# A change to a kernel

A Trainium2 kernel in Tile. Each change is traced through the code before it is run; then its result is given, and at the end why.

## The inputs

From the reference program:

~~~python
D_MODEL = 1024
BATCH = 1
SEQ = 2048
DEPTH = 1
GLA_HEADS = 4
GLA_DK = 64
GLA_DV = 128
GLA_QK_WIDTH = GLA_HEADS * GLA_DK
GLA_WIDTH = GLA_HEADS * GLA_DV
GATE_RANK = 16
GATE_NORMALIZER = 16.0
CHUNK = 64
CONV_WIDTH = D_MODEL // 2
CONV_GROUPS = 8
CONV_K = 3
MIX_WIDTH = GLA_WIDTH + CONV_WIDTH
D_FF = int(math.ceil(8 * D_MODEL / 3 / 256) * 256)
NORM_EPS = 1e-6
COL_Q = GLA_QK_WIDTH
COL_K = GLA_QK_WIDTH
COL_V = GLA_WIDTH
COL_G = GLA_WIDTH
COL_A = GATE_RANK
COL_CB = CONV_WIDTH
COL_CC = CONV_WIDTH
COL_CH = CONV_WIDTH
IN_COLS = COL_Q + COL_K + COL_V + COL_G + COL_A + COL_CB + COL_CC + COL_CH
kernel_name = "hymba_gla_shortconv_block"
_drawn_inputs = setup_inputs
def setup_inputs(seed: int = 0) -> dict:
    key = jax.random.key(seed)
    ks = jax.random.split(key, 16)
    f32 = jnp.float32
    n = lambda k, shape, scale: (jax.random.normal(k, shape, f32) * scale)
    return {
        "x": n(ks[0], (BATCH, SEQ, D_MODEL), 1.0),
        "norm1_g": 1.0 + n(ks[1], (DEPTH, D_MODEL), 0.02),
        "w_in": n(ks[2], (DEPTH, D_MODEL, IN_COLS), D_MODEL ** -0.5),
        "w_gate_up": n(ks[3], (DEPTH, GATE_RANK, GLA_QK_WIDTH), GATE_RANK ** -0.5),
        "b_gate": n(ks[4], (DEPTH, GLA_QK_WIDTH), 0.01),
        "gla_norm_g": 1.0 + n(ks[5], (DEPTH, GLA_DV), 0.02),
        "conv_w": n(ks[6], (DEPTH, CONV_K, CONV_WIDTH), CONV_K ** -0.5),
        "w_out": n(ks[7], (DEPTH, MIX_WIDTH, D_MODEL), MIX_WIDTH ** -0.5),
        "norm2_g": 1.0 + n(ks[8], (DEPTH, D_MODEL), 0.02),
        "w_ffn_gate": n(ks[9], (DEPTH, D_MODEL, D_FF), D_MODEL ** -0.5),
        "w_ffn_up": n(ks[10], (DEPTH, D_MODEL, D_FF), D_MODEL ** -0.5),
        "w_ffn_down": n(ks[11], (DEPTH, D_FF, D_MODEL), D_FF ** -0.5),
        "norm_f_g": 1.0 + n(ks[12], (D_MODEL,), 0.02),
    }
def setup_inputs(seed=0):
    import zlib
    import numpy as np
    out = dict(_drawn_inputs(seed))
    spreads = {}
    factors = {'b_gate': 8.0, 'gla_norm_g': 6.834, 'norm2_g': 4.98, 'norm_f_g': 2.887}
    for name, (base, spread) in spreads.items():
        noise = np.random.default_rng([zlib.crc32(name.encode()), seed]).standard_normal(out[name].shape)
        drawn = base * np.exp(spread * noise) if base else spread * noise
        out[name] = __import__('jax').numpy.asarray(drawn.astype(out[name].dtype))
    for name, factor in factors.items():
        out[name] = (out[name] * factor).astype(out[name].dtype)
    return out
~~~

## The kernel

This version passes the check below. Parts that the changes do not touch are left out, as marked.

~~~python
from contextlib import ExitStack, contextmanager
from collections import deque
from functools import partial
from itertools import chain
import concourse.bass as bass
import concourse.tile as tile
from concourse import mybir
from concourse._compat import with_exitstack
from concourse.masks import make_identity
F32 = mybir.dt.float32
F32R = mybir.dt.float32r
U32 = mybir.dt.uint32
# ... lines 13 to 17 left out
P = 128
D = 1024
SEQ = 2048
PB = 512
NB = SEQ // PB
KD = D // P
PT = PB // P
# ... lines 25 to 28 left out
LAST_GROUP = GROUPS[-1]
EARLY = 7
EPS = 1e-6
# ... lines 32 to 37 left out
C_G1, C_G2, C_GF, C_BG, C_GN, C_CW = 0, 8, 16, 24, 26, 27
N_SMALL = 39
@with_exitstack
def tile_hymba_block(ctx, tc, x, xt, win, wa, wgu, wout, wffn, wdown, wdown_first, small, out):
    nc = tc.nc
    act, dve, pool, pe = nc.scalar, nc.vector, nc.gpsimd, nc.tensor
    def pool_of(name, bufs, **kw):
        return ctx.enter_context(tc.tile_pool(name=name, bufs=bufs, **kw))
    const = pool_of("const", 1)
    opp = pool_of("opp", 28)
    rawp = pool_of("rawp", 2)
    wqp = pool_of("wqp", 4)
    tp = pool_of("tp", 9)
    tiny = pool_of("tiny", 2)
# ... lines 52 to 54 left out
    mixer = mixing.enter_context(tc.tile_pool(name="mixer", bufs=1))
    mtiny = mixing.enter_context(tc.tile_pool(name="mtiny", bufs=2))
    bx = [mixing.enter_context(tc.tile_pool(name="bx", bufs=11)), None]
    ident = const.tile([P, P], F32, name="ident")
    make_identity(nc, ident)
    ones = const.tile([P, P], F32, name="ones")
# ... lines 61 to 73 left out
    wa_sb = mixer.tile([P, 23 * 32], F32R, name="wa_sb")
# ... lines 75 to 87 left out
    s_kq, s_d, s_v, s_g = scratch("sk", 4), scratch("sd", 2), scratch("sv", 4), scratch("sg", 4)
# ... lines 89 to 99 left out
        for half in range(2)
# ... lines 101 to 108 left out
    def col(c):
        return sml[:, c : c + 1]
    def bank(name="mm"):
        return ps.tile([P, PB], F32, name=name, tag="mm")
    def tt(name):
        return tp.tile([P, PB], F32, name=name, tag="t")
    def bt(name, shape=(P, PB)):
        return bx[0].tile(list(shape), F32, name=name, tag="b")
    def load(dst, src):
        return nc.sync.dma_start(dst, src)
    def store(dst, src):
        return nc.sync.dma_start(dst, src)
# ... lines 121 to 124 left out
    def behind(marks):
        with ExitStack() as stack:
            for m in marks:
                stack.enter_context(tc.issue_after(m.ins))
            yield
    tails, late, ordered = {}, [], []
    def queued(eng, issue):
        with behind([tails[eng]] if eng in tails else []):
            tails[eng] = issue()
        return tails[eng]
    def catch_up():
        while late:
            last_lo[:] = [queued(dve, late.pop(0))]
    def split_in_order(src, hi, lo, gain=None):
        scale = 1.0 if gain is None else gain
        last_hi[:] = [queued(act, lambda: act.activation(hi, src, AF.Copy, scale=scale))]
        catch_up()
        top = hi.bitcast(F32)
        if gain is None:
            late.append(lambda: dve.tensor_tensor(lo, src, top, ALU.subtract))
        else:
            late.append(
                lambda: dve.scalar_tensor_tensor(lo, src, gain, top, ALU.mult, ALU.subtract)
            )
    def split(src, hi, lo):
        if ordered:
            return split_in_order(src, hi, lo)
        last_hi[:] = [act.activation(hi, src, AF.Copy)]
        last_lo[:] = [dve.tensor_tensor(lo, src, hi.bitcast(F32), ALU.subtract)]
        return last_lo[0]
# ... lines 155 to 163 left out
    def column_rstd(ssq, n, rb=None):
        rb = ssq if rb is None else rb
        tot = bank("tot")
        pe.matmul(tot[:], ones[:], ssq[:], start=True, stop=True)
        finish_rstd(rb, tot, n)
        return rb
    def position_rstd(n, *sums, into=()):
        s, rb = bank("rs"), bank("rb_ps")
        tot, v, l = [s[:, i * PT : (i + 1) * PT] for i in range(3)]
        y = tiny.tile([P, PT], F32, name="py", tag="py")[:]
        for t in range(PT):
# ... lines 175 to 179 left out
        dve.tensor_scalar(v, tot, 1.0 / n, EPS, ALU.mult, ALU.add)
        rsqrt_by_exponent(v, l, y)
        rep = bt("rep", (P, PT, P))
        last_rep[:] = [
            dve.tensor_copy(rep[:], y.rearrange("p (t c) -> p t c", c=1).to_broadcast([P, PT, P]))
        ]
        for dst in (rb, *into):
            for t in range(PT):
                pe.transpose(dst[:, t * P : (t + 1) * P], rep[:, t, :], ident[:])
        return rb
    def rsqrt_by_exponent(v, l, y):
        li = l.bitcast(I32)
        dve.tensor_scalar(li, v.bitcast(I32), 1, None, ALU.arith_shift_right)
        dve.tensor_scalar(y.bitcast(I32), li, -1, 0x5F3759DF, ALU.mult, ALU.add)
        for _ in range(3):
            dve.tensor_tensor(l, v, y, ALU.mult)
            dve.scalar_tensor_tensor(l, l, -0.5, y, ALU.mult, ALU.mult)
            dve.scalar_tensor_tensor(y, l, 1.5, y, ALU.add, ALU.mult)
    last_rep = []
    def finish_rstd(v, tot, n, rb=None):
        l, y0 = bt("l"), bt("y0")
        act.activation(l[:], tot[:], AF.Ln, bias=eps[:], scale=1.0 / n)
        act.activation(y0[:], l[:], AF.Exp, scale=-0.5)
        dve.tensor_scalar(v[:], tot[:], 1.0 / n, EPS, ALU.mult, ALU.add)
        newton((v if rb is None else rb)[:], v[:], l[:], y0[:])
    background = []
    pace, ahead, hurry = [0], [], []
    def step():
        while background:
            try:
                next(background[0])
                return
            except StopIteration:
                background.pop(0)
    def tick():
        pace[0] += 1
        if pace[0] % 2 == 0 or hurry:
            step()
        elif ahead and pace[0] % 4 == 1:
            next(ahead[0], None)
    def in_turn(one, *others):
        for other in others:
            for _ in other:
                yield
                if next(one, True) is None:
                    yield
        yield from one
# ... lines 227 to 235 stand in the diff
    def split_op(src):
        o = opp.tile([P, 2, PB], F32R, name="op", tag="op")
        split(src, o[:, 0, :], o[:, 1, :])
        return o
    def no_operands():
        return {b: [] for _, b in PRODUCTS}
    def combine(src, g, rb, put):
        order = [kj for k in range(4) for kj in ((k, 0), (k, 1), (k + 4, 1), (k + 4, 0))]
        ahead = deque()
        def fetch():
            if order:
                k, j = order.pop(0)
                h = bt("h")
                load(h[:], src(k, j))
                ahead.append((k, j, h))
        def quad():
            k, j, h = ahead.popleft()
            fetch()
            return scaled(col(g + k), rb[j], h)
        fetch()
        fetch()
        for k in range(4):
            b11 = quad()
            put("B11", k, b11)
            yield
            b12, t1 = quad(), bt("t1")
            pool.tensor_tensor(t1[:], b12[:], b11[:], ALU.subtract)
            put("T1", k, t1)
            yield
            b22 = quad()
            pool.tensor_tensor(t1[:], b22[:], t1[:], ALU.subtract)
            put("T2", k, t1)
            yield
            pool.tensor_tensor(b12[:], b22[:], b12[:], ALU.subtract)
            put("T3", k, b12)
            yield
            b21 = quad()
            put("B21", k, b21)
            yield
            pool.tensor_tensor(t1[:], b21[:], t1[:], ALU.subtract)
            put("T4", k, t1)
            yield
            put("B22", k, b22)
            yield
    halves = []
    def weight_quarter(src):
# ... lines 282 to 284 left out
        else:
            h = wqp.tile([P, 2, PB], F32R, name="wq", tag="wq")
            if n == PB // 2:
                halves.append(h[:, :, n:])
            h = h[:, :, 0:n]
        split(src, h[:, 0, :], h[:, 1, :])
        catch_up()
        return h
    def raw_weights(src):
        n = src.shape[-1]
        raw = rawp.tile([P, 4 * PB], F32, name="raw", tag="raw")[:, 0 : 4 * n]
        raw = raw.rearrange("p (a n) -> p a n", a=4)
        raw_loads.append(load(raw, src))
        return raw
    def unit_weights(src, raw=None, between=()):
        raw = raw_weights(src) if raw is None else raw
        between = iter(between)
        def others():
            for job in next(between, ()):
                job()
        n = src.shape[-1]
# ... lines 306 to 314 stand in the diff
        others()
        w["A12"] = weight_quarter(a12)
# ... lines 317 to 323 stand in the diff
        others()
        halves.clear()
        return w
    def product_step(o, w, op, k, first):
        n = len(op)
        c = slice(k * P, (k + 1) * P)
        wh, wl = w[:, 0, c], w[:, 1, c]
        xh, xl = op[k][:, 0, :], op[k][:, 1, :]
        pe.matmul(o[:], wh, xh, start=first and k == 0, stop=False, skip_group_check=True)
        pe.matmul(o[:], wh, xl, start=False, stop=False, skip_group_check=True)
        return pe.matmul(o[:], wl, xh, start=False, stop=k == n - 1, skip_group_check=True)
    def unit(src, ops, into=None, onto=None, raw=None, between=()):
        w = unit_weights(src, raw, between)
        if ordered:
            catch_up()
            ordered.clear()
        unit_splits[:] = last_hi + last_lo
        with behind(unit_splits):
            for y, o in unsplit:
                split(y[:], o[:, 0, :], o[:, 1, :])
        unsplit.clear()
        def mul(i, o=None):
            first = o is None
            o = bank() if first else o
            n, m = PRODUCTS[i]
            for k in range(len(ops[m])):
                product_step(o, w[n], ops[m], k, first)
            tick()
            return o
        def plus(t, o):
            dve.tensor_tensor(t[:], o[:], t[:], ALU.add)
            return t
        def copied(name, o, at):
            if onto is not None:
                return plus(onto[at], o)
            t = tt(name) if into is None else into[at]
            last_out[:] = [act.activation(t[:], o[:], AF.Copy)]
# ... lines 361 to 373 left out
        if into is not None or onto is not None:
            copied("c21", oa, (1, 0))
        return [(0, 0, c11, False), (1, 1, c22, False), (0, 1, c12, False), (1, 0, oa, True)]
    def settled(c, in_psum):
        if not in_psum:
            return c
        s = tt("c11")
        act.activation(s[:], c[:], AF.Copy)
        return s
    last_silu = []
    def silu(c, in_psum):
        s = tt("sg") if in_psum else c
        last_silu[:] = [act.activation(s[:], c[:], AF.Silu)]
        return s
    def row_stats(b):
        ssq = mtiny.tile([P, PT, 2], F32, name="ssq", tag="ssq")
        def fetch(t):
            xs = [bt("xn") for _ in range(2)]
            for e, xn in enumerate(xs):
                r0 = b * PB + t * P
                load(xn[:], x[r0 : r0 + P, e * PB : (e + 1) * PB])
            return xs
        nxt = fetch(0)
        yield
        for t in range(PT):
            xs = nxt
            if t + 1 < PT:
                nxt = fetch(t + 1)
            with behind(last_out or unit_splits):
                for e, xn in enumerate(xs):
                    act.activation(xn[:], xn[:], AF.Square, accum_out=ssq[:, t, e : e + 1])
# ... lines 405 to 493 stand in the diff
            return v, l, y
        def spread(v, l, y):
            for f in (
                lambda: dve.tensor_tensor(l[:], y[:], y[:], ALU.mult),
                lambda: dve.scalar_tensor_tensor(l[:], l[:], -0.5, v[:], ALU.mult, ALU.mult),
                lambda: dve.scalar_tensor_tensor(v[:], l[:], 1.5, y[:], ALU.add, ALU.mult),
            ):
                queued(dve, f)
            rep = bt("rep", (P, PT, P))
            for t in range(PT):
                queued(
                    dve,
                    lambda: dve.tensor_copy(
                        rep[:, t, :], v[:, t : t + 1].to_broadcast([P, P])
                    ),
                )
            return rep
        def turn(rep, mark):
            rb = bank("rb_ps")
            with behind([mark]):
# ... lines 514 to 652 stand in the diff
        return y
    def gate_weights():
        raw = bt("wa", (P, KD, 32))
        load(raw[:], wa)
        top = wa_sb[:, 0 : 12 * 32].rearrange("p (k e c) -> p k e c", e=6, c=16)
        low = wa_sb[:, 12 * 32 : 20 * 32].rearrange("p (k e c) -> p k e c", e=4, c=16)
        r0, r1 = raw[:, 0:4, 0:16], raw[:, 4:8, 0:16]
        with behind(unit_splits):
            split(r0, top[:, :, 2, :], top[:, :, 3, :])
            split(r0, top[:, :, 4, :], top[:, :, 5, :])
            split(r1, low[:, :, 2, :], low[:, :, 3, :])
        yield
    def h1_ahead():
        def put(n, k, h):
            if n in WHOLE:
                store(s_h1[n][k][:], h[:])
                return
            hi, lo = [bx[0].tile([P, PB], F32R, name=e, tag="b") for e in ("hi", "lo")]
            split(h[:], hi[:], lo[:])
# ... lines 672 to 679 stand in the diff
        for _, n in PRODUCTS:
            ops[n] = [(load_whole if n in WHOLE else load_pair)(p) for p in src[n]]
        return ops
    def load_whole(src):
        o = opp.tile([P, 2, PB], F32R, name="op", tag="op")
        load(o[:, 1, :].bitcast(F32), src[:])
        split(o[:, 1, :].bitcast(F32), o[:, 0, :], o[:, 1, :])
        return o
    def load_pair(src):
        o = opp.tile([P, 2, PB], F32R, name="op", tag="op")
        load(o[:].bitcast(F32), src[:])
        return o
    def second_factor():
        low = slice(64, 96)
        factor = carry.rearrange("p h c -> p (h c)")
        with tc.issue_after(last_hi[0].ins):
            act.activation(wgu_sb[:], factor[0:96, 0:256], AF.Copy)
        dve.tensor_tensor(
# ... lines 698 to 715 stand in the diff
        for j in range(2):
            stack = bx[0].tile([96, PB], F32R, name="a_sb", tag="b")
            r, low = [slice(32 * n, 32 * n + 32) for n in (j, 1 - j)]
            act.activation(stack[r, :], a[r, :], AF.Copy)
            act.activation(stack[64:96, :], a[r, :], AF.Copy)
            dve.tensor_tensor(stack[low, :], a[r, :], stack[r, :].bitcast(F32), ALU.subtract)
            stacks.append(stack)
        yield
        for j in range(2):
            small = decays[2 * half + j] = [
                mtiny.tile([P, 2, PT], F32, name=n, tag=n, bufs=4) for n in ("em", "dn", "el")
            ]
            for i in range(2):
                z = bank("z")
                pe.matmul(
                    z[:], wgu_sb[:, i * P : (i + 1) * P], stacks[j][:], start=True, stop=True
                )
                forget_gate(2 * half + j, i, z, *small)
                yield
    def forget_gate(b, i, z, em, dn, el):
        bg = col(C_BG + i)
        t1, t2 = bt("g1"), bt("g2")
        act.activation(t1[:], z[:], AF.Abs, bias=bg)
        dve.tensor_scalar(t2[:], z[:], bg, 0.0, ALU.add, ALU.min)
        act.activation(t1[:], t1[:], AF.Exp, scale=-1.0)
        act.activation(t1[:], t1[:], AF.Ln, bias=one_t)
        dve.tensor_tensor(t2[:], t2[:], t1[:], ALU.subtract)
        for t in range(PT):
            s = slice(t * P, (t + 1) * P)
            dve.tensor_tensor_scan(t1[:, s], ones[:], t2[:, s], 0.0, ALU.mult, ALU.add)
# ... lines 746 to 748 left out
        dve.tensor_tensor(dd, bs, bs[:, :, 63:64].to_broadcast([P, PT, P]), ALU.subtract)
        act.activation(el[:, i, :], dd[:, :, P - 1], AF.Exp, scale=1.0 / 16.0)
        dve.tensor_tensor(dn[:, i, :], em[:, i, :], el[:, i, :], ALU.mult)
        store(s_d[b][i][:], t2[:])
    def in_proj(half, ops, raw=None, between=()):
        def units():
            if half == 0:
                yield unit(win[2], ops, raw=raw, between=between)
            for u in range(0 if half else 3, 12):
                yield unit(win[u], ops)
        units = units()
        for dst, i0 in ((s_kq, 0), (s_kq, 2), (s_v, 0), (s_v, 2)):
            if half == 0 and dst is s_kq:
                continue
            for r, j, c, p in next(units):
                store(dst[2 * half + j][i0 + r][:], settled(c, p)[:])
        for i0 in (0, 2):
            for r, j, c, p in next(units):
                store(s_g[2 * half + j][i0 + r][:], silu(c, p)[:])
        background.append(gla_half(half))
        for i0 in (0, 2):
            cc = {(r, j): settled(c, p) for r, j, c, p in next(units)}
            ch = {(r, j): c for r, j, c, _ in next(units)}
            for r in range(2):
                i = i0 + r
                left = halo[:, i, :]
                for j in range(2):
                    s = tp.tile([P, PB + 2], F32, name="u", tag="t")
                    dve.tensor_tensor(s[:, 2:], ch[r, j][:], cc[r, j][:], ALU.mult)
                    act.activation(s[:, 0:2], left, AF.Copy)
# ... lines 779 to 787 left out
            for r, j, c, _ in next(units):
# ... lines 789 to 792 left out
                dst = s_mix[2 * half + j][i0 + r]
# ... lines 794 to 817 left out
    done = set()
# ... lines 819 to 821 left out
        for dst, src in ((kq, s_kq[b]), (e[:, 2:4, :], s_d[b]), (vt, s_v[b]), (g, s_g[b])):
# ... lines 823 to 854 left out
    def gla_outputs(b, t, kq, kt, v, g):
        first = b == 0 and t == 0
        _, dn, el = decays[b]
# ... lines 858 to 862 left out
        if b < NB - 1 or t < PT - 1:
# ... lines 864 to 870 left out
            for i in range(2):
                last = el[:, i, t : t + 1]
# ... lines 873 to 880 left out
        ssq, l, y0 = [mtiny.tile([P, HEADS], F32, name=n, tag=n) for n in ("hsq", "hl", "hy")]
# ... lines 882 to 898 left out
    def plain_weights(src, n):
        raw = rawp.tile([P, 4, PB], F32, name="raw", tag="raw")
# ... lines 901 to 916 left out
    def out_proj(half, ops, ahead=None, rest=None):
        ssq = []
        ws = chain.from_iterable(plain_weights(wout[u], 4) for u in range(4))
        for d0 in range(0, KD, 2):
# ... lines 921 to 942 left out
            if d0 == 0:
                ssq += [
                    tiny.tile([P, PB], F32, name=f"ssx{j}", tag=f"ssx{j}", bufs=1)
# ... lines 946 to 955 left out
    def h2_first(ssq, ops):
        for _ in range(6):
            yield
        rb = []
        for j in range(2):
            rb.append(tiny.tile([P, PB], F32, name="rb2", tag="rb"))
# ... lines 962 to 978 left out
        for _ in range(4):
# ... lines 980 to 993 left out
        rb = []
# ... lines 995 to 1005 left out
        ops, loads = no_operands(), raw_loads[-2]
        for _, n in PRODUCTS:
# ... lines 1008 to 1012 left out
    def ffn_up(half, ops):
        for m in range(NF // 2):
# ... lines 1015 to 1019 left out
            b11, b12, b21, b22 = [sg[r, j] for r in range(2) for j in range(2)]
# ... lines 1021 to 1042 left out
    def ffn_down(half):
# ... lines 1044 to 1046 left out
        for u, m0 in enumerate(GROUPS):
            ms = range(m0, m0 + (3 if u else 2))
            last = m0 == LAST_GROUP
            if last:
                drain_background()
            raw = None
            if u:
                raw = raw_weights(wdown[4 * u - 4])
# ... lines 1055 to 1058 left out
            if last and half:
                begun = set()
                ssq = [
                    tiny.tile([P, PB], F32, name=f"ssx{j}", tag=f"ssx{j}", bufs=1) for j in range(2)
# ... lines 1063 to 1100 left out
            ssq = tiny.tile([P, PB], F32, name="ssx0", tag="ssx0", bufs=1)
# ... lines 1102 to 1114 left out
    def last_unit(src, ops, b12, y, ssq):
        raw = raw_weights(src)
# ... lines 1117 to 1127 left out
        def factors(j):
            v, y0 = [tiny.tile([P, PT], F32, name="py", tag="py") for _ in range(2)]
            l = totals[j][:, PT : 2 * PT]
            dve.tensor_scalar(v[:], totals[j][:, 0:PT], 1.0 / D, EPS, ALU.mult, ALU.add)
            rsqrt(v[:], v[:], l, y0[:])
            rep = bt("rep", (P, PT, P))
            c = v.rearrange("p (t c) -> p t c", c=1)
            last_rep[:] = [dve.tensor_copy(rep[:], c.to_broadcast([P, PT, P]))]
            return rep
        def spread(j, rep):
            rb = bank("rb_ps")
            for t in range(PT):
                turned = pe.transpose(rb[:, t * P : (t + 1) * P], rep[:, t, :], ident[:])
            act.activation(ssq[j][:], rb[:], AF.Copy)
            return rb, turned
        def scale(j, d, rb):
            eng, by = (dve, rb) if rb is not None else (pool, ssq[j])
            eng.tensor_tensor(y[d, j], y[d, j], by[:], ALU.mult)
            store(out[2 + j, :, d, :], y[d, j])
        for d in range(KD - 2):
# ... lines 1148 to 1152 left out
        for j in range(2):
            for r in range(2):
                o = bank()
                for i in range(2):
                    with ExitStack() as stack:
                        if j or r or i:
                            stack.enter_context(tc.issue_after(done.ins))
                        if j and r and i:
                            rb, done = spread(0, rep)
                            add_up(1, ssq[1], True)
                            stack.enter_context(tc.issue_after(done.ins))
                        for k in range(len(b12)):
                            done = product_step(o, w[2 * r + i], columns[j][i], k, i == 0)
# ... lines 1166 to 1170 left out
                yy = y[KD - 2 + r, j]
                added = dve.tensor_tensor(yy, o[:], yy, ALU.add)
                q[j] = tt("q")
                with tc.issue_after(tables.ins):
                    act.activation(q[j][:], yy, AF.Square)
                gain(KD - 2 + r, j)
                if not r:
                    pool.tensor_tensor(ssq[j][:], ssq[j][:], q[j][:], ALU.add)
                if j and not r:
                    add_up(0, ssq[0], True)
                    add_up(0, q[0], False)
                    rep = factors(0)
        for d in (4, 7):
            with tc.issue_after(added.ins):
                scale(0, d, rb)
        add_up(1, q[1], False)
        rep = factors(1)
        rb1, _ = spread(1, rep)
# ... lines 1189 to 1201 stand in the diff
    drain_background(lambda: len(background) < 2)
    ops = load_pairs(s_h1)
    background.append(gate(1, ops))
    in_proj(1, ops)
    drain_background(lambda: (1, PT - 1) in done)
    ssq = out_proj(0, build_mix(0))
    drain_background(lambda: (3, PT - 1) in done)
    h2 = no_operands()
    ssq = out_proj(1, build_mix(1), h2_first(ssq, h2), h2_rest(h2))
    ahead.append(h2_ahead(ssq))
    mixing.close()
    bx[:] = [
        ctx.enter_context(tc.tile_pool(name=n, bufs=bufs, reuse_waits="tile"))
        for n, bufs in (("fx", 11), ("fo", 3))
    ]
    for half in range(2):
        ffn_up(half, load_h2() if half else h2)
        ffn_down(half)
    drain_background()
    for _ in ahead[0]:
        pass
_INS = ["x", "xt", "win", "wa", "wgu", "wout", "wffn", "wdown", "wdown_first", "small"]
_OUTS = [((NB, P, KD, PB), "float32")]
def _layout(i):
# ... lines 1226 to 1237 left out
    win = [unit(w, s, s + P) for s in (k, q, v, v + 256, g, g + 256)]
    for i0 in (0, 256):
        win += [unit(w, s + i0, s + i0 + P) for s in (cc, ch, cb)]
    wa = np.zeros((P, KD, 32), w.dtype)
    wa[:, :, :16] = w[:, a : a + 16].reshape(KD, P, 16).transpose(1, 0, 2)
# ... lines 1243 to 1248 left out
    def stream(m, n, group):
        t = np.stack([tiles(m, d * P) for d in range(KD)])
        t = t.reshape(KD // group, group, -1, P, P).transpose(0, 2, 1, 3, 4).reshape(n, 16, P, P)
        return t.transpose(0, 2, 1, 3).reshape(n, P, 4, PB)
    wd = np.asarray(i["w_ffn_down"])[0]
    def down(m0, n):
        us = []
        for d0 in range(0, KD, 2):
            t0, t1 = [tiles(wd, (d0 + e) * P)[2 * m0 : 2 * (m0 + n)] for e in range(2)]
            us.append(np.stack([t0[0::2], t0[1::2], t1[1::2], t1[0::2]]))
# ... lines 1259 to 1281 left out
def kernel(**inputs):
# ... lines 1283 to 1289 left out
    arrays, args = {}, []
    for name in _INS:
        a = given[name]
        arrays[f"in_{name}_dram"] = a
        args.append(
            nc.dram_tensor(
# ... lines 1296 to 1298 left out
    for i, (shape, dtype) in enumerate(_OUTS):
        dt = _mybir.dt.from_np(_np.dtype(dtype))
        args.append(nc.dram_tensor(f"out_{i}_dram", shape, dt, kind="ExternalOutput").ap())
# ... lines 1302 to 1306 left out
~~~

## The check

Each version is built for the chip and then run in the instruction-level simulator with its race detector on. The run must end, and the outputs must be finite and agree with the reference within bounds. A version can fail by a data race, a semaphore race, a deadlock, NaN or inf, wrong values, a read of memory that it has not written, or a refusal by the build. The simulator fills memory that was never written with NaN and refuses most reads of bytes that still belong to an earlier tile. Tile gives a tile its slot at its first write; tiles of one tag take their slots in the order in which the code first writes them, while other ready work may be reordered; a deadlock over slots is found when the kernel is built.

## Change 1, to the kernel above

~~~diff
--- before.py
+++ after.py
@@ -227,9 +227,6 @@
     def unhurried():
         hurry.clear()
         yield
-    def pause(n):
-        for _ in range(n):
-            yield
     def drain_background(until=lambda: False):
         while background and not until():
             step()
@@ -306,9 +303,14 @@
         a11, a12, a22, a21 = [raw[:, i, :] for i in range(4)]
         s1 = rawp.tile([P, PB], F32, name="s1", tag="s1", bufs=1)[:, 0:n]
         w = {"A11": weight_quarter(a11)}
-        pool.tensor_tensor(s1, a21, a22, ALU.add)
-        pool.tensor_tensor(a21, a11, a21, ALU.subtract)
-        pool.tensor_tensor(a11, s1, a11, ALU.subtract)
+        def mix(*args):
+            if ordered:
+                queued(dve, lambda: dve.tensor_tensor(*args))
+            else:
+                pool.tensor_tensor(*args)
+        mix(s1, a21, a22, ALU.add)
+        mix(a21, a11, a21, ALU.subtract)
+        mix(a11, s1, a11, ALU.subtract)
         w["S1"] = weight_quarter(s1)
         others()
         w["S2"] = weight_quarter(a11)
@@ -317,7 +319,7 @@
         others()
         w["S3"] = weight_quarter(a21)
         others()
-        pool.tensor_tensor(a12, a12, a11, ALU.subtract)
+        mix(a12, a12, a11, ALU.subtract)
         w["S4"] = weight_quarter(a12)
         others()
         w["A22"] = weight_quarter(a22)
@@ -405,89 +407,105 @@
             yield
         dve.tensor_tensor(ssq[:, :, 0], ssq[:, :, 0], ssq[:, :, 1], ALU.add)
         squares[b] = ssq
-    def rows_rstd(ssq):
+    def rows_rstd(ssq, rb):
         v, l, y = [mtiny.tile([P, PT], F32, name=n, tag=n) for n in ("msq", "rl", "ry")]
         dve.tensor_scalar(v[:], ssq, 1.0 / D, EPS, ALU.mult, ALU.add)
         rsqrt_by_exponent(v[:], l[:], y[:])
-        rb_ps, rep = bank("rb_ps"), bt("rep", (P, PT, P))
+        rep = bt("rep", (P, PT, P))
         for t in range(PT):
             dve.tensor_copy(rep[:, t, :], y[:, t : t + 1].to_broadcast([P, P]))
-            pe.transpose(rb_ps[:, t * P : (t + 1) * P], rep[:, t, :], ident[:])
-        return rb_ps
+        yield
+        rb.append(bank("rb_ps"))
+        for t in range(PT):
+            pe.transpose(rb[0][:, t * P : (t + 1) * P], rep[:, t, :], ident[:])
+        yield
     rbs, squares = {}, {}
     def opening():
-        w_raw = rawp.tile([P, 4, PB], F32, name="raw", tag="raw")
-        h, raw_op, rows, w = {}, {}, {}, {}
-        for j in range(2):
-            for k in range(KD):
-                if j:
-                    h[k, j] = bt("h")
-                elif k < 4:
-                    h[k, j] = tiny.tile(
-                        [P, PB], F32, name="h", tag=("ssx0", "ssx1", "rb", "rb")[k],
-                        bufs=1 if k < 2 else 2,
-                    )
-                else:
-                    h[k, j] = tt("h")
+        rows, h, x_op, w, o, xts = {}, {}, {}, {}, {}, {}
+        raw = [rawp.tile([P, 4, PB], F32, name="raw", tag="raw") for _ in range(2)]
+        q = tt("q")
+        def fetch_w(u, i):
+            load(raw[u][:, i, :], win[u][:, i, :])
         def fetch_x(k, j):
             load(h[k, j][:], xt[j, :, k, :])
-        def fetch_w(i):
-            load(w_raw[:, i, :], win[0][:, i, :])
-        def fetch_rows(b, t):
-            rows[b, t] = opp.tile([P, 2 * PB], F32, name="xr", tag="op")
+        for b in range(2):
+            squares[b] = mtiny.tile([P, PT, 2], F32, name="ssq", tag="ssq")
+            for t in range(PT):
+                rows[b, t] = opp.tile([P, 2 * PB], F32, name="xr", tag="op")
+        for k in range(4):
+            h[k, 0] = tiny.tile(
+                [P, PB], F32, name="h", tag=("ssx0", "ssx1", "rb", "rb")[k], bufs=1 if k < 2 else 2
+            )
+            h[k + 4, 0] = tt("h")
+        for k in range(KD):
+            h[k, 1] = bt("h")
+        def fetch_rows(b, t, c=None):
+            f = slice(0, 2 * PB) if c is None else slice(c * PB, (c + 1) * PB)
             r0 = b * PB + t * P
-            load(rows[b, t][:], x[r0 : r0 + P, :])
-        warm = bank("warm")
-        for _ in range(12):
-            pe.matmul(warm[:, 0:P], ones[:], ones[:], start=True, stop=True)
-        fetch_w(0)
-        fetch_x(0, 0)
-        fetch_w(3)
-        for k in (1, 2, 3):
-            fetch_x(k, 0)
-        fetch_w(1)
-        fetch_x(4, 0)
-        fetch_w(2)
-        fetch_x(5, 0)
-        for t in (0, 1):
-            fetch_rows(0, t)
-        for k in (6, 7):
-            fetch_x(k, 0)
-        for t in (2, 3):
-            fetch_rows(0, t)
+            load(rows[b, t][:, f], x[r0 : r0 + P, f])
+        for t in range(PT):
+            fetch_rows(0, t, 0)
+        fetch_w(0, 0)
+        fetch_w(0, 3)
+        for t in range(PT):
+            fetch_rows(0, t, 1)
+        fetch_w(0, 1)
+        fetch_w(0, 2)
+        fetch_w(1, 0)
+        fetch_rows(1, 0)
+        fetch_rows(1, 1)
+        fetch_w(1, 1)
+        fetch_rows(1, 2)
+        fetch_rows(1, 3)
+        fetch_w(1, 3)
+        fetch_w(1, 2)
         for k in range(KD):
             fetch_x(k, 1)
-        raw = raw_weights(win[1])
-        for t in range(PT):
-            fetch_rows(1, t)
-        raw2 = raw_weights(win[2])
+        for k in range(4):
+            fetch_x(k, 0)
         for i in range(6):
             load(
                 carry[16 * i : 16 * i + 16, 0:2, :],
                 wgu[0:16, :].rearrange("p (h c) -> p h c", c=P),
             )
+        gates = gate_weights()
         ordered.append(True)
-        def weight(n, src):
-            w[n] = wqp.tile([P, 2, PB], F32R, name="wq", tag="wq")
-            split(src, w[n][:, 0, :], w[n][:, 1, :])
-        def operand(k, j):
-            x = raw_op[k, j] = opp.tile([P, 2, PB], F32R, name="op", tag="op")
-            split_in_order(h[k, j][:], x[:, 0, :], x[:, 1, :], col(C_G1 + k))
-        def square(b, t):
-            if b not in squares:
-                squares[b] = mtiny.tile([P, PT, 2], F32, name="ssq", tag="ssq")
-            r = rows[b, t][:]
+        def weight(u, n):
+            i = ("A11", "A12", "A22", "A21").index(n)
+            if u:
+                w[u, n] = opp.tile([P, 2, PB], F32R, name="wq", tag="op")
+            else:
+                w[u, n] = wqp.tile([P, 2, PB], F32R, name="wq", tag="wq")
+            split(raw[u][:, i, :], w[u, n][:, 0, :], w[u, n][:, 1, :])
+        def turned(c):
+            for k in range(4 * c, 4 * c + 4):
+                xts[k] = bank("xt")
+            for t in range(PT):
+                for k in range(4):
+                    pe.transpose(
+                        xts[4 * c + k][:, t * P : (t + 1) * P],
+                        rows[0, t][:, (4 * c + k) * P : (4 * c + k + 1) * P], ident[:],
+                    )
+        def taken(k):
+            x_op[k] = opp.tile([P, 2, PB], F32R, name="op", tag="op")
+            split_in_order(xts[k][:], x_op[k][:, 0, :], x_op[k][:, 1, :], col(C_G1 + k))
+        def square(b, t, c):
+            f = slice(c * PB, (c + 1) * PB) if b == 0 else slice(0, 2 * PB)
+            r, s = rows[b, t][:, f], squares[b][:, t, c : c + 1]
             queued(
                 act,
-                lambda: act.activation(
-                    r, r, AF.Square, accum_out=squares[b][:, t, 0:1]
-                ),
+                lambda: act.activation(q[:] if b == 0 else r, r, AF.Square, accum_out=s),
             )
-        def first_estimate(b):
+        def estimate(b):
             v, l, y = [mtiny.tile([P, PT], F32, name=n, tag=n) for n in ("msq", "rl", "ry")]
-            ssq = squares[b][:, :, 0]
+            s = squares[b]
+            if b == 0:
+                queued(
+                    dve, lambda: dve.tensor_tensor(s[:, :, 0], s[:, :, 0], s[:, :, 1], ALU.add)
+                )
             queued(
-                dve, lambda: dve.tensor_scalar(v[:], ssq, 1.0 / D, EPS, ALU.mult, ALU.add)
+                dve,
+                lambda: dve.tensor_scalar(v[:], s[:, :, 0], 1.0 / D, EPS, ALU.mult, ALU.add),
             )
             queued(act, lambda: act.activation(l[:], v[:], AF.Ln))
             queued(act, lambda: act.activation(y[:], l[:], AF.Exp, scale=-0.5))
@@ -514,139 +532,153 @@
                 for t in range(PT):
                     done = pe.transpose(rb[:, t * P : (t + 1) * P], rep[:, t, :], ident[:])
             return rb, done
-        def keep(b, rb):
-            rbs[b] = bt("rb")
-            queued(act, lambda: act.activation(rbs[b][:], rb[:], AF.Copy))
-        def normed(k, j):
+        def normed(k, j, rb):
             y = h[k, j][:]
+            src = xts[k][:] if (k, j) in in_psum else y
             queued(
                 dve,
                 lambda: dve.scalar_tensor_tensor(
-                    y, y, col(C_G1 + k), rbs[j][:], ALU.mult, ALU.mult
+                    y, src, col(C_G1 + k), rb[:], ALU.mult, ALU.mult
                 ),
             )
-        def out(o, dst, j):
-            c = tt("c")
-            queued(dve, lambda: dve.tensor_tensor(c[:], o[:], rbs[j][:], ALU.mult))
-            store(dst[:], c[:])
-        def difference(y, a, b):
-            queued(dve, lambda: dve.tensor_tensor(y[:], a[:], b[:], ALU.subtract))
         ops = no_operands()
         def final(n, k, y):
-            o = opp.tile([P, 2, PB], F32R, name="op", tag="op")
-            ops[n].append(o)
-            split(y[:], o[:, 0, :], o[:, 1, :])
+            p = opp.tile([P, 2, PB], F32R, name="op", tag="op")
+            ops.setdefault(n, []).append(p)
+            split(y[:], p[:, 0, :], p[:, 1, :])
+        def difference(n, k):
+            y, a, b = {
+                "T1": (h[k, 0], h[k, 1], h[k, 0]), "T2": (h[k, 0], h[k + 4, 1], h[k, 0]),
+                "T3": (h[k, 1], h[k + 4, 1], h[k, 1]), "T4": (h[k, 0], h[k + 4, 0], h[k, 0]),
+            }[n]
+            queued(dve, lambda: dve.tensor_tensor(y[:], a[:], b[:], ALU.subtract))
+            final(n, k, y)
         def made(n):
             for k in range(4):
-                b11, b12, b21, b22 = h[k, 0], h[k, 1], h[k + 4, 0], h[k + 4, 1]
-                y, a, b = {
-                    "B11": (b11, None, None), "B21": (b21, None, None), "B22": (b22, None, None),
-                    "T1": (b11, b12, b11), "T2": (b11, b22, b11), "T3": (b12, b22, b12),
-                    "T4": (b11, b21, b11),
-                }[n]
-                if a is not None:
-                    difference(y, a, b)
-                final(n, k, y)
-        o = {(u, r, j): None for u in range(2) for j in range(2) for r in range(2)}
-        def step3(acc, q, k, x, first, last):
+                difference(n, k)
+        def step3(acc, wq, k, p, first, last):
             c = slice(k % 4 * P, (k % 4 + 1) * P)
-            pe.matmul(acc[:], q[:, 0, c], x[:, 0, :], start=first, stop=False)
-            pe.matmul(acc[:], q[:, 1, c], x[:, 0, :], start=False, stop=False)
-            return pe.matmul(acc[:], q[:, 0, c], x[:, 1, :], start=False, stop=last)
-        def column(k, j):
+            pe.matmul(acc[:], wq[:, 0, c], p[:, 0, :], start=first, stop=False)
+            pe.matmul(acc[:], wq[:, 1, c], p[:, 0, :], start=False, stop=False)
+            return pe.matmul(acc[:], wq[:, 0, c], p[:, 1, :], start=False, stop=last)
+        def column(u, j, r, k):
+            if k == 0:
+                o[u, j, r] = bank()
+            n = (("A11", "A12"), ("A21", "A22"))[r][k // 4]
+            p = ops[("B12", "B22")[k // 4]][k % 4] if j else x_op[k]
+            return step3(o[u, j, r], w[u, n], k, p, k == 0, k == KD - 1)
+        def out(u, j, r):
+            c, acc = tt("c"), o[u, j, r]
+            if j:
+                queued(act, lambda: act.activation(c[:], acc[:], AF.Copy))
+            else:
+                queued(dve, lambda: dve.tensor_tensor(c[:], acc[:], rb0[:], ALU.mult))
+            store(s_kq[j][2 * u + r][:], c[:])
+        in_psum = [(k, 0) for k in range(4, KD)]
+        warm = bank("warm")
+        for _ in range(12):
+            pe.matmul(warm[:, 0:P], ones[:], ones[:], start=True, stop=True)
+        turned(0)
+        for t in range(PT):
+            square(0, t, 0)
+        weight(0, "A11")
+        taken(0)
+        weight(0, "A21")
+        taken(1)
+        square(0, 0, 1)
+        taken(2)
+        square(0, 1, 1)
+        taken(3)
+        for k in range(3):
             for r in range(2):
-                if k == 0:
-                    o[0, r, j] = bank()
-                q = w[(("A11", "A12"), ("A21", "A22"))[r][k // 4]]
-                last = step3(o[0, r, j], q, k, raw_op[k, j], k == 0, k == KD - 1)
-            return last
-        weight("A11", w_raw[:, 0, :])
-        operand(0, 0)
-        weight("A21", w_raw[:, 3, :])
-        for k in (1, 2, 3):
-            operand(k, 0)
-        weight("A12", w_raw[:, 1, :])
-        operand(4, 0)
-        weight("A22", w_raw[:, 2, :])
-        operand(5, 0)
-        square(0, 0)
-        square(0, 1)
-        operand(6, 0)
-        operand(7, 0)
-        square(0, 2)
-        square(0, 3)
+                mark = column(0, 0, r, k)
+        with behind([mark]):
+            turned(1)
+        weight(0, "A12")
+        square(0, 2, 1)
+        taken(4)
+        weight(0, "A22")
+        taken(5)
+        square(0, 3, 1)
+        for k in range(3, 7):
+            for r in range(2):
+                if k < 6:
+                    mark = column(0, 0, r, k)
+                else:
+                    taken(6)
+                    break
+        est = estimate(0)
+        weight(1, "A11")
+        rep = spread(*est)
+        taken(7)
+        rb_ps, done = turn(rep, mark)
+        with behind([done]):
+            for k in range(6, KD):
+                for r in range(2):
+                    mark = column(0, 0, r, k)
+        rb0 = bt("rb")
+        queued(act, lambda: act.activation(rb0[:], rb_ps[:], AF.Copy))
+        weight(1, "A12")
         catch_up()
-        for k in range(KD):
-            column(k, 0)
-        operand(0, 1)
-        est = first_estimate(0)
-        operand(1, 1)
-        operand(2, 1)
+        for k in range(4, KD):
+            normed(k, 0, rb0)
+        square(1, 0, 0)
+        square(1, 1, 0)
+        with behind([mark]):
+            for k in range(KD):
+                mark = column(1, 0, 0, k)
+        weight(1, "A21")
+        catch_up()
+        out(0, 0, 0)
+        out(0, 0, 1)
+        square(1, 2, 0)
+        square(1, 3, 0)
+        for k in range(4):
+            final("B21", k, h[k + 4, 0])
+        est = estimate(1)
+        weight(1, "A22")
         rep = spread(*est)
         catch_up()
-        for k in range(3):
-            mark = column(k, 1)
-        rb, turned = turn(rep, mark)
-        operand(3, 1)
-        keep(0, rb)
-        operand(4, 1)
-        operand(5, 1)
-        normed(0, 0)
-        operand(6, 1)
-        normed(1, 0)
-        operand(7, 1)
+        rb1, done = turn(rep, mark)
+        with behind([done]):
+            for k in range(KD):
+                mark = column(1, 0, 1, k)
+        for k in range(KD):
+            normed(k, 1, rb1)
+            if k == 1:
+                out(1, 0, 0)
+            if k == 6:
+                out(1, 0, 1)
+            final(("B12", "B22")[k // 4], k % 4, h[k, 1])
         catch_up()
-        with behind([turned]):
-            for k in range(3, KD):
-                column(k, 1)
-        normed(2, 0)
-        out(o[0, 0, 0], s_kq[0][0], 0)
-        normed(3, 0)
-        out(o[0, 1, 0], s_kq[0][1], 0)
-        for n, i in (("A11", 0), ("A21", 3)):
-            weight(n, raw[:, i, :])
-        made("B11")
-        square(1, 0)
-        square(1, 1)
-        for n, i in (("A12", 1), ("A22", 2)):
-            weight(n, raw[:, i, :])
-        square(1, 2)
-        square(1, 3)
-        for k in range(4, KD):
-            normed(k, 0)
-        est = first_estimate(1)
+        with behind([mark]):
+            for k in range(KD):
+                for r in range(2):
+                    mark = column(0, 1, r, k)
+        raw2 = raw_weights(win[2])
+        for k in range(4):
+            normed(k, 0, rb0)
+            final("B11", k, h[k, 0])
+        made("T1")
         catch_up()
-        rep = spread(*est)
-        def second(j, i):
+        for r in range(2):
+            out(0, 1, r)
+        with behind([mark]):
             for r in range(2):
-                if i == 0:
-                    o[1, r, j] = bank()
-                q = w[(("A11", "A12"), ("A21", "A22"))[r][i]]
-                for k in range(4 * i, 4 * i + 4):
-                    last = step3(o[1, r, j], q, k, raw_op[k, j], k == 0, k == KD - 1)
-            return last
-        rb, turned = turn(rep, second(0, 0))
-        keep(1, rb)
-        with behind([turned]):
-            for j, i in ((0, 1), (1, 0), (1, 1)):
-                second(j, i)
-        for k in range(4):
-            normed(k, 1)
-        for r in range(2):
-            out(o[0, r, 1], s_kq[1][r], 1)
-        for k in range(4, KD):
-            normed(k, 1)
-        made("T1")
+                for k in range(KD):
+                    mark = column(1, 1, r, k)
+        del ops["B12"]
+        for _ in gates:
+            pass
+        catch_up()
+        steps = gate(0, ops, mark)
+        next(steps)
+        made("T2")
         between = [
-            [partial(made, "T2")],
-            [partial(out, o[1, r, 0], s_kq[0][2 + r], 0) for r in range(2)],
-            [partial(made, "B21")],
-            [partial(out, o[1, r, 1], s_kq[1][2 + r], 1) for r in range(2)]
-            + [partial(made, "T3")],
-            [partial(made, "B22")],
+            [lambda: out(1, 1, 0)], [lambda: out(1, 1, 1)], [partial(made, "T3")], [],
             [partial(made, "T4")],
         ]
-        return ops, raw2, between
+        return ops, raw2, between, steps
     def scaled(g, rb, h, into=None):
         y = h if into is None else into
         dve.scalar_tensor_tensor(y[:], h[:], g, rb[:], ALU.mult, ALU.mult)
@@ -672,8 +704,9 @@
             for e, y in enumerate((hi, lo)):
                 store(s_h1[n][k][:, e, :], y[:].bitcast(F32))
         for b in (2, 3):
-            rbs[b] = rows_rstd(squares[b][:, :, 0])
-            yield
+            rb = []
+            yield from rows_rstd(squares[b][:, :, 0], rb)
+            rbs[b] = rb[0]
         yield from combine(lambda k, j: xt[2 + j, :, k, :], C_G1, (rbs[2], rbs[3]), put)
     def load_pairs(src):
         ops = no_operands()
@@ -698,18 +731,20 @@
             wgu_sb[low, :], factor[low, 0:256], wgu_sb[low, :].bitcast(F32), ALU.subtract
         )
         dve.memset(carry[:], 0.0)
-    def gate(half, ops):
+    def gate(half, ops, mark=None):
         a = bank("a_ps")
         names = "B11", "T1", "B21", "B22"
-        for n in names:
-            for k in range(4):
-                q = {"B11": 3 * k + 1, "T1": 3 * k, "B21": 2 * k + 13, "B22": 2 * k + 12}[n]
-                w = wa_sb[:, 32 * q : 32 * q + P]
-                for e in range(2):
-                    pe.matmul(
-                        a[:], w, ops[n][k][:, e, :], start=(n, k, e) == ("B11", 0, 0),
-                        stop=n == "B22" and k == 3 and e == 1, skip_group_check=True,
-                    )
+        with behind([mark] if mark else []):
+            for n in names:
+                for k in range(4):
+                    q = {"B11": 3 * k + 1, "T1": 3 * k, "B21": 2 * k + 13, "B22": 2 * k + 12}[n]
+                    w = wa_sb[:, 32 * q : 32 * q + P]
+                    for e in range(2):
+                        pe.matmul(
+                            a[:], w, ops[n][k][:, e, :],
+                            start=(n, k, e) == ("B11", 0, 0),
+                            stop=n == "B22" and k == 3 and e == 1, skip_group_check=True,
+                        )
         stacks = []
         if half == 0:
             second_factor()
@@ -1189,13 +1224,11 @@
         for d in range(KD):
             scale(1, d, None if d in (2, 5) else rb1)
     act.preload_act_table_set("natural_log_exp_and_others")
-    ops, raw, between = opening()
+    ops, raw, between, steps = opening()
     hurry.append(True)
     background.extend(
         [
-            pause(1), gate_weights(), pause(5), in_turn(gate(0, ops), row_stats(2), row_stats(3)),
-            unhurried(),
-            h1_ahead(),
+            in_turn(steps, row_stats(2), row_stats(3)), unhurried(), h1_ahead(),
         ]
     )
     in_proj(0, ops, raw, between)
~~~

### Trace

1. The diff in order.
 - `pause` is removed.
 - `unit_weights`: four `pool.tensor_tensor` calls become `mix`, on DVE while `ordered` is set. They touch `raw` and `s1`.
 - `rows_rstd` becomes a generator: one "b" tile, then one PSUM bank.
 - `opening`: block 0's `x_op` operands now come from PE transposes of row tiles into `xt` banks (tag "mm"). Unit 1 weights and row tiles sit in tag "op". `h`, `q` and `c` use tags "t" and "b" and the `tiny` tags. Operands are made through `taken`, `final` and `made`. `between` changes and the gate starts inside.
 - `h1_ahead` uses `yield from rows_rstd`.
 - `gate` gains `mark`.
 - The call site unpacks four values and shortens `background`.

2. `mix`. Does an in-place write overtake a deferred low half? `weight_quarter` ends in `catch_up()`, so the low half of A11 is emitted before `mix(a11, s1, a11, ...)`. A12 is likewise caught up before `mix(a12, a12, a11, ...)`. The lambda runs inside `queued` at once, so late binding does not bite. The operands are fp32 in SBUF, legal on DVE.

3. `rows_rstd`. `rep` is filled, a yield follows, then the bank is taken and four transposes read `rep`. `rb[0]` exists when `rbs[b] = rb[0]` runs, because `yield from` exhausts the generator first. This closes.

4. PSUM order: warm, xt0..3, o[0,0,0], o[0,0,1], xt4..7, rb_ps, o[1,0,0], rb1, o[1,0,1] and so on. The bank count is in a left-out line; the core has 8. With 8, xt4 takes the eighth, xt5 takes warm's, and xt6 and xt7 take xt0's and xt1's. Those are freed by `taken(0)` and `taken(1)`, whose low halves are emitted before `turned(1)`. rb_ps takes xt2's and o[1,0,0] takes xt3's. `normed(4..7, 0)` and `out(0, 0, r)` free more before rb1 is needed. No cycle appears.

5. PSUM operands on DVE. `normed(k, 0)` for k of 4 to 7 reads `xts[k]` from PSUM and `rb0` from SBUF. `normed(k, 1)` reads `h` from SBUF and `rb1` from PSUM. `out` at j = 0 reads one PSUM tile and `rb0`. The Trainium skill's PSUM page allows at most one PSUM tensor input per VectorE instruction, and each form has one.

6. Tag "op", 28 slots: rows 8, `x_op` 8, unit 1 weights 4, B21, B12 and B22 12, then B11 and the T's. By first writes, the eight row tiles and the eight `x_op` tiles are within the first 28 and so take slots no earlier "op" tile had. The later ones reuse rows, then `x_op`, then unit 1 weights and B12, whose readers come earlier in the code. Seven operand sets of 4 fill 28 at the end. This closes.

7. Deferred low halves. `split_in_order` does three things in order: it queues the high half on ACT, calls `catch_up()`, then does `late.append(...)` for its own low half. So the newest low half is not an instruction until the next split or an explicit `catch_up()`. Neither `queued` nor `square` flushes `late`. Is every low half emitted before the matmul that reads it? `step3` reads `p[:, 1, :]` for each k.

8. First trip. After `taken(3)`, `late` holds only the low half of x3. Columns 0, 1 and 2 read x0, x1 and x2, whose low halves were flushed by `weight(0, "A21")`, `taken(2)` and `taken(3)`. The A11 low half went out in `taken(0)` and the A21 one in `taken(1)`. This trip closes.

9. Second trip. `weight(0, "A12")` flushes x3, `taken(4)` flushes A12, `weight(0, "A22")` flushes x4, and `taken(5)` flushes A22 and then appends x5. `square(0, 3, 1)` flushes nothing. The loop `for k in range(3, 7)` then emits `column(0, 0, r, k)` for k = 3, 4 and 5. The flush of x5 comes only with `taken(6)`, in the k = 6 trip. At k = 5, `pe.matmul(acc[:], wq[:, 0, c], p[:, 1, :], ...)` is therefore emitted for r = 0 and 1 before any instruction writes `x_op[5][:, 1, :]`.

10. Does anything order the read behind the later write? Tile tracks dependencies in the order in which instructions are traced, so the later DVE write becomes a write-after-read behind the matmul. The `mark` edges point between PE instructions only. The tile's slot was given at the ACT write of the high half, and by step 6 it is a fresh one, so bytes `[:, 1, :]` have had no writer.

11. Third trip, same test. `taken(7)` appends x7. Then come `turn(rep, mark)` and the columns for k = 6 and 7, with no flush before `weight(1, "A12")`. Column 7 also reads an unwritten low half. x6 was flushed by `weight(1, "A11")`, so column 6 is sound.

12. The remaining places. `column(1, 0, 0, k)` follows an explicit `catch_up()`, as do `column(1, 0, 1, k)` and both j = 1 passes. `made` is safe: `difference` for k follows the flush of the preceding split on that buffer, T1 after B11 for example. `gate_weights` now splits in ordered mode, and `catch_up()` follows before `gate`. The `between` list has 5 entries against 6 `others()` calls.

13. Weighing. The banks, slots and engine rules close. The low halves of x5 and x7 do not: the matmuls are traced before their writers, so on every schedule they read never-written bytes. Column 5 is met first. NaN would follow into `o[0, 0, r]` and `s_kq`, but the read itself comes before that. The forecast is a failure by an unwritten read, with NaN as the nearest other label.

Verdict before the run: it reads memory that it has not written, or goes out of bounds (chance of passing: 6 in 100).

### Result

The version read memory that it had not written, or went out of bounds.

~~~text
RuntimeError: Attempt to read data for sbuf tensor op_641 (id: 56) accessed memory that's uninitialized
~~~

## Trying a fix

Steps 9 and 11 found it: the uninitialized `op_641` fits `x_op[5]`, whose low half step 9 leaves in `late`, though the message does not name the operand. A repair must emit that half, and the one of `x_op[7]`, before their columns; `catch_up()` there suffices.

~~~diff
--- before.py
+++ after.py
@@ -601,4 +601,5 @@
         taken(5)
         square(0, 3, 1)
+        catch_up()
         for k in range(3, 7):
             for r in range(2):
@@ -612,4 +613,5 @@
         rep = spread(*est)
         taken(7)
+        catch_up()
         rb_ps, done = turn(rep, mark)
         with behind([done]):
~~~

Each added `catch_up()` emits the one pending low half on DVE, so columns 5 and 7 are traced after their writers and wait for them. No tile, bank or slot is added, and nothing those subtractions need comes later, so no cycle should arise. The later columns already stand behind a flush. What remains is a second fault that the unwritten read hid, in values or in the gate's new place; that seems less likely than a pass. Chance of passing: 86 in 100.

The patched version passed the check.

The pass confirms that the two flushes together suffice; neither hunk was run alone, and the patched version was not run on a chip. The patch cures the fault: both low halves now have a traced writer ahead of the matmuls that read them. Each `catch_up()` issues a subtraction that was pending anyway, so no part of the change is given up. That `op_641` is `x_op[5]` stays an inference. The printed code shows no further place to mend.

## Why change 1 failed

Rule, from `split_in_order` and from Tile's tracing: a low half put in `late` becomes an instruction at the next split or explicit `catch_up()`, and a reader traced before that point does not wait for it. Before the change a `catch_up()` stood ahead of `for k in range(KD): column(k, 0)`.

A chip would be harmed by the code's own order: the product by the low half would use whatever the slot held, as nothing else fills it first.

The trace in hindsight. The forecast was right, and by the true cause. Steps 7, 9 and 10 decide the case, and they hold; the result bears them out in kind, though the message names a tile and no instruction. The second fault, in step 11, was not reached in the failing run and is mended together with the first, so no run shows it alone. Step 4 rested on the left-out bank count. The failing version got past the build, where a deadlock over slots is found, so steps 4 and 6 hold on that point. The patched version keeps the same bank, slot and gate code, and its pass speaks for steps 4, 6 and 12.

To carry over. When a change reorders code that defers some writes through a list such as `late`, list which deferred writes are still unissued at each reader, and check that a flush is traced before any reader of the bytes they write.
